# Transformer layer: two FFNs around dilated attention and an S5 branch

A Trainium2 kernel in Tile, and a series of changes to it. Each change is traced through the code, then its result is given.

The kernel keeps eight row tiles `X` in SBUF (stored in `Xd` during most of the mixer) and runs an FFN, a mixer of dilated attention and an S5 state-space branch, and a second FFN with a final norm. Weights stream through `next_unit`, which loads raw tiles by DMA, splits each into an F32R high and low part, and works a few units ahead; `mm3` then forms each product with a weight from three TensorE matmuls. Python generators interleave side work (`bias_tables`, `s5_base`, `s5_all`, `att_all`) with the main loops, one side step per yield of the main generator. Nearly all SBUF tiles share tag `g` (45 slots of 4 KiB) and tag `h` (7 slots of 2 KiB), and PSUM is eight single-buffered bank tags. Tile orders every reader and writer, and a slot passes on once all accesses to its earlier tile are done.

## The inputs

The reference program's inputs, by name, type and shape:

~~~text
x: float32 [1, 1024, 1024]
ffn1_norm: float32 [1, 1024]
ffn1_w_gate: float32 [1, 1024, 2816]
ffn1_w_up: float32 [1, 1024, 2816]
ffn1_w_down: float32 [1, 2816, 1024]
mix_norm: float32 [1, 1024]
w_in: float32 [1, 1024, 4864]
gate_bias: float32 [1, 2048]
rel_bias_table: float32 [32, 12]
ssm_a_re: float32 [1, 32, 64]
ssm_a_im: float32 [1, 32, 64]
ssm_log_dt: float32 [1, 32]
ssm_b_re: float32 [1, 32, 64, 16]
ssm_b_im: float32 [1, 32, 64, 16]
ssm_c_re: float32 [1, 32, 16, 64]
ssm_c_im: float32 [1, 32, 16, 64]
ssm_d: float32 [1, 512]
ssm_w_glu: float32 [1, 512, 1024]
w_attn_branch: float32 [1, 256, 1024]
w_ssm_branch: float32 [1, 512, 1024]
w_out: float32 [1, 1024, 1024]
ffn2_norm: float32 [1, 1024]
ffn2_w_gate: float32 [1, 1024, 2816]
ffn2_w_up: float32 [1, 1024, 2816]
ffn2_w_down: float32 [1, 2816, 1024]
final_norm: float32 [1024]
~~~

## The kernel

This version passes the check below.

~~~python
import math
from contextlib import ExitStack
import numpy as np
import concourse.bass as bass
import concourse.tile as tile
from concourse import mybir
from concourse._compat import with_exitstack
F32 = mybir.dt.float32
F32R = mybir.dt.float32r
I32 = mybir.dt.int32
AF = mybir.ActivationFunctionType
OP = mybir.AluOpType
AX = mybir.AxisListType
S = 1024
D = 1024
KD = 8
NT = 8
FF = 2816
NF = FF // 128
EPS = 1e-6
NEG = -1e30
DIL = (1, 4, 16)
NB, MAXD = 32, 2048
def _bucket(dist):
    if dist < NB // 2:
        return dist
    v = np.log(np.float32(dist) / np.float32(NB // 2)) / np.float32(math.log(MAXD / (NB // 2)))
    return min(NB // 2 + int(np.float32(v) * np.float32(NB - NB // 2)), NB - 1)
@with_exitstack
def tile_layer(ctx: ExitStack, tc: tile.TileContext, w, out: bass.AP, taps=None):
    nc = tc.nc
    ctx.enter_context(tc.manual_schedule())
    consts = ctx.enter_context(tc.tile_pool(name="consts", bufs=1))
    sb = ctx.enter_context(tc.tile_pool(name="sb", bufs=1))
    ps = ctx.enter_context(tc.tile_pool(name="ps", bufs=1, space=bass.MemoryType.PSUM))
    dram = ctx.enter_context(tc.tile_pool(name="dram", bufs=1, space=bass.MemoryType.DRAM))
    V, A, G, P = nc.vector, nc.scalar, nc.gpsimd, nc.tensor
    def bank(i):
        return ps.tile([128, 512], F32, name=f"bank{i}", tag=f"bank{i}")
    def slot(name, dt=F32):
        return sb.tile([128, 1024], dt, name=name, tag="g", bufs=45)
    def half_slot(name):
        return sb.tile([128, 512], F32, name=name, tag="h", bufs=7)
    def dt_(shape, name):
        return dram.tile(list(shape), F32, name=name)
    def split(hi, lo, src, scale=None):
        A.copy(out=hi, in_=src)
        V.tensor_tensor(out=lo, in0=src, in1=hi.bitcast(F32), op=OP.subtract)
    pid = half_slot("pid")[:, :128]
    G.iota(pid, pattern=[[1, 128]], base=0, channel_multiplier=-1, allow_small_or_imprecise_dtypes=True)
    ident = consts.tile([128, 128], F32, name="ident")
    V.tensor_scalar(ident, pid, 0.0, None, op0=OP.is_equal)
    gains = consts.tile([128, 3, KD], F32, name="gains")
    gbias = consts.tile([128, 16], F32, name="gbias")
    RB = 3
    stream = []
    st = {"load": 0, "split": 0, "use": 0, "ahead": 3}
    raws, units = {}, {}
    def _load():
        n = st["load"]
        r = slot("wraw")
        stream[n](r)
        raws[n] = r
        st["load"] += 1
    def pump(split_to):
        split_to = min(split_to, len(stream))
        while st["split"] < split_to:
            n = st["split"]
            if n >= st["load"]:
                _load()
            r = raws.pop(n)
            hi, lo = slot("whi", F32R), slot("wlo", F32R)
            split(hi, lo, r)
            units[n] = (hi, lo)
            st["split"] += 1
        while st["load"] < min(len(stream), st["split"] + RB):
            _load()
    def next_unit(ahead=None):
        n = st["use"]
        st["use"] += 1
        pump(n + 1 + (st["ahead"] if ahead is None else ahead))
        return units.pop(n)
    def cols(ap, c0, n=128):
        k = ap.shape[0] // 128
        src = ap.rearrange("(k p) c -> p k c", p=128)[:, :, c0:c0 + n]
        return lambda r: nc.sync.dma_start(out=r.rearrange("p (k c) -> p k c", k=k), in_=src)
    def rows(ap, r0):
        return lambda r: nc.sync.dma_start(out=r, in_=ap[r0:r0 + 128, :])
    def mm3(pt, lhs, rhs, start, stop):
        P.matmul(pt, lhsT=lhs[0], rhs=rhs[0], start=start, stop=False)
        P.matmul(pt, lhsT=lhs[0], rhs=rhs[1], start=False, stop=False)
        P.matmul(pt, lhsT=lhs[1], rhs=rhs[0], start=False, stop=stop)
    def proj(pt, u, hT, sl, n=KD, off=0, step=128):
        for k in range(n):
            kk = slice(off + step * k, off + step * k + 128)
            mm3(pt, (u[0][:, kk], u[1][:, kk]), (hT[k][0][:, sl], hT[k][1][:, sl]), k == 0, k == n - 1)
    HALF = (slice(0, 512), slice(512, 1024))
    X, XN = {}, {}
    def rsqrt(r, y, t):
        V.tensor_scalar(r.bitcast(I32), y.bitcast(I32), 1, None, op0=OP.logical_shift_right)
        V.tensor_scalar(r.bitcast(I32), r.bitcast(I32), -1, 0x5F3759DF, op0=OP.mult, op1=OP.add)
        for _ in range(4):
            V.tensor_scalar(t, r, r, y, op0=OP.mult, op1=OP.mult)
            V.tensor_scalar(t, t, -0.5, 1.5, op0=OP.mult, op1=OP.add)
            V.tensor_tensor(out=r, in0=r, in1=t, op=OP.mult)
    def rstd_of(t, sq):
        s4 = sb.tile([128, 4], F32, name="s4", tag="s4", bufs=4)
        A.activation(out=sq, in_=X[t], func=AF.Square, accum_out=s4[:, 0:1])
        V.tensor_scalar(s4[:, 0:1], s4[:, 0:1], 1.0 / D, EPS, op0=OP.mult, op1=OP.add)
        rsqrt(s4[:, 1:2], s4[:, 0:1], s4[:, 2:3])
        return s4[:, 1:2]
    def norm_tile(t):
        XN[t] = slot("xn")
        r = rstd_of(t, XN[t])
        V.tensor_scalar(XN[t], X[t], r, None, op0=OP.mult)
    def norm_half(h, gi, banks, hT):
        for k in range(KD):
            pt = bank(banks[k % len(banks)])
            for i in range(4):
                P.transpose(pt[:, i * 128:(i + 1) * 128], XN[4 * h + i][:, k * 128:(k + 1) * 128], ident)
            hi, lo = hT[k][0][:, HALF[h]], hT[k][1][:, HALF[h]]
            A.activation(out=hi, in_=pt, func=AF.Copy, scale=gains[:, gi, k:k + 1])
            V.scalar_tensor_tensor(lo, pt, gains[:, gi, k:k + 1], hi.bitcast(F32),
                                   op0=OP.mult, op1=OP.subtract)
        for i in range(4):
            del XN[4 * h + i]
    def new_hT():
        return [(slot("hhi", F32R), slot("hlo", F32R)) for _ in range(KD)]
    def ffn_units(i):
        g, u, d = (w[f"ffn{i}_w_{n}"][0] for n in ("gate", "up", "down"))
        for c in range(0, NF, 2):
            for f in ((c, c + 1) if c == 0 else (c,)):
                stream.append(cols(g, f * 128))
                stream.append(cols(u, f * 128))
            if c:
                stream.extend(rows(d, f * 128) for f in (c - 2, c - 1))
                stream.append(cols(g, (c + 1) * 128))
                stream.append(cols(u, (c + 1) * 128))
        stream.extend(rows(d, f * 128) for f in (NF - 2, NF - 1))
    def ffn(hT, gi, after_tile):
        aT = {}
        def half(f, h, wg, wu):
            if h == 0:
                aT[f] = (slot("ahi", F32R), slot("alo", F32R))
            pg, pu = bank(h), bank(2 + h)
            proj(pg, wg, hT, HALF[h])
            yield
            proj(pu, wu, hT, HALF[h])
            s = half_slot("sg")
            A.activation(out=s, in_=pg, func=AF.Silu)
            V.tensor_tensor(out=s, in0=pu, in1=s, op=OP.mult)
            split(aT[f][0][:, HALF[h]], aT[f][1][:, HALF[h]], s)
            yield
        def down(c, tiles=None):
            dw = [next_unit(), next_unit()]
            for t in range(NT):
                for hh in range(2):
                    p = bank(4 + (2 * t + hh) % 3)
                    tt = slice(128 * t, 128 * t + 128)
                    for j in range(2):
                        a = aT[c + j]
                        mm3(p, (a[0][:, tt], a[1][:, tt]), (dw[j][0][:, HALF[hh]], dw[j][1][:, HALF[hh]]),
                            j == 0, j == 1)
                    V.scalar_tensor_tensor(X[t][:, HALF[hh]], p, 0.5, X[t][:, HALF[hh]],
                                           op0=OP.mult, op1=OP.add)
                if tiles:
                    tiles(t)
                if t % 2:
                    yield
            del aT[c], aT[c + 1]
        u0 = [(next_unit(3), next_unit(2))]
        yield from half(0, 0, *u0[0])
        u0.append((next_unit(1), next_unit(0)))
        yield from half(1, 0, *u0[1])
        norm_half(1, gi, (4, 5, 6), hT)
        yield from half(0, 1, *u0[0])
        yield from half(1, 1, *u0[1])
        for c in range(2, NF, 2):
            for j in range(2):
                wg, wu = next_unit(), next_unit()
                yield from half(c + j, 0, wg, wu)
                yield from half(c + j, 1, wg, wu)
                if j == 0:
                    yield from down(c - 2)
        yield from down(NF - 2, after_tile)
    Ed = dt_((12, 128, 384), "Ed")
    def later(n, gen):
        for _ in range(n):
            yield
        yield from gen
    def bias_tables():
        for g, d in enumerate(DIL):
            tab = consts.tile([4, NB], F32, name=f"tab{g}")
            A.dma_start(out=tab, in_=w["rel_bias_table"][:, 4 * g:4 * g + 4].rearrange("b h -> h b"),
                        allow_slow_non_contiguous=True)
            e = half_slot("e")[:4, :384]
            G.memset(e, NEG)
            s = 0
            while s <= 128:
                b, s1 = _bucket(s * d), s
                while s1 < 128 and _bucket((s1 + 1) * d) == b:
                    s1 += 1
                V.tensor_copy(out=e[:, 255 - s1:256 - s], in_=tab[:, b:b + 1].to_broadcast([4, s1 - s + 1]))
                s = s1 + 1
            G.dma_start(out=Ed[4 * g:4 * g + 4], in_=e[:, None, :].to_broadcast([4, 128, 384]))
            yield
    def bias_tile(g, hp):
        t = half_slot("T").rearrange("p (j k) -> p j k", j=2)
        src = bass.AP(tensor=Ed.tensor, offset=Ed.offset + (4 * g + 2 * hp) * 49152 + 127,
                      ap=[[383, 128], [49152, 2], [1, 256]])
        G.dma_start(out=t, in_=src)
        if DIL[g] == 16:
            G.memset(t[64:128, :, 128:192], NEG)
        return t
    T5 = 8
    PW = consts.tile([128, 2, 16, T5 + 1], F32, name="PW")
    AW = consts.tile([128, 2, 16, T5], F32, name="AW")
    AIS = consts.tile([128, 2, 16], F32, name="AIS")
    BB = consts.tile([128, 2, 16, 16], F32, name="BB")
    BD = consts.tile([128, 2, 16, 2, 16], F32, name="BD")
    CT = consts.tile([128, 2, 16, 16], F32, name="CT")
    DC = consts.tile([128, 4], F32, name="DC")
    DEL = consts.tile([128, 16], F32, name="DEL")
    Kd = dt_((4, 128, 256), "Kd")
    MAGIC = 12582912.0
    def s5_base():
        z = [sb.tile([128, 16], F32, name=f"z{i}", tag=f"z{i}") for i in range(18)]
        zi = [sb.tile([128, 16], I32, name=f"zi{i}", tag=f"zi{i}") for i in range(3)]
        lre, lim, ldt = z[0], z[1], z[2]
        raw = half_slot("raw")[:16, :384].rearrange("p (i x) -> p i x", i=3)
        A.dma_start(out=raw[:, 0], in_=w["ssm_a_re"][0].rearrange("(p a) n -> p (a n)", a=2))
        A.dma_start(out=raw[:, 1], in_=w["ssm_a_im"][0].rearrange("(p a) n -> p (a n)", a=2))
        ld = sb.tile([16, 2], F32, name="ld", tag="ld")
        A.dma_start(out=ld, in_=w["ssm_log_dt"][0].rearrange("(p a) -> p a", a=2))
        A.dma_start(out=DC, in_=w["ssm_d"][0].rearrange("(u p) -> p u", p=128), allow_slow_non_contiguous=True)
        bq = [slot("bq")[:, :256].rearrange("p (a c) -> p a c", c=16) for _ in range(2)]
        for i, nm in enumerate(("ssm_b_re", "ssm_b_im")):
            A.dma_start(out=bq[i], in_=bass.AP(tensor=w[nm].tensor, offset=w[nm].offset,
                                               ap=[[16, 128], [2048, 16], [1, 16]]))
        yield
        for a in range(2):
            V.tensor_copy(out=raw[:, 2, a * 64:(a + 1) * 64], in_=ld[:, a:a + 1].to_broadcast([16, 64]))
        pt = bank(7)
        for i in range(3):
            P.transpose(pt[:, i * 16:i * 16 + 16], raw[:, i, :], ident[:16, :16])
        for i in range(3):
            V.tensor_copy(out=z[i], in_=pt[:, i * 16:i * 16 + 16])
        yield
        def tt(o, a, b, op):
            V.tensor_tensor(out=o, in0=a, in1=b, op=op)
        def rne(o, x, scale):
            V.tensor_scalar(o, x, scale, None, op0=OP.mult)
            V.tensor_scalar(o, o, MAGIC, None, op0=OP.add)
            V.tensor_scalar(o, o, -MAGIC, None, op0=OP.add)
        def poly(o, x, cs):
            V.tensor_scalar(o, x, cs[0], cs[1], op0=OP.mult, op1=OP.add)
            for c in cs[2:]:
                tt(o, o, x, OP.mult)
                V.tensor_scalar(o, o, c, None, op0=OP.add)
        def pow2(o, k):
            V.tensor_scalar(zi[0], k, 127.0, 8388608.0, op0=OP.add, op1=OP.mult)
            V.tensor_copy(out=o, in_=zi[0].bitcast(F32))
        def exp_(o, x, k, r, t):
            V.tensor_scalar(o, x, -110.0, 90.0, op0=OP.max, op1=OP.min)
            rne(k, o, 1.4426950408889634)
            V.scalar_tensor_tensor(r, k, -0.693359375, o, op0=OP.mult, op1=OP.add)
            V.scalar_tensor_tensor(r, k, 2.12194440e-4, r, op0=OP.mult, op1=OP.add)
            poly(t, r, (1.9875691500e-4, 1.3981999507e-3, 8.3334519073e-3, 4.1665795894e-2,
                        1.6666665459e-1, 5.0000001201e-1))
            tt(t, t, r, OP.mult)
            tt(t, t, r, OP.mult)
            tt(t, t, r, OP.add)
            V.tensor_scalar(o, t, 1.0, None, op0=OP.add)
            rne(t, k, 0.5)
            tt(k, k, t, OP.subtract)
            pow2(r, t)
            tt(o, o, r, OP.mult)
            pow2(r, k)
            tt(o, o, r, OP.mult)
        dt, mag, th = z[3], z[4], z[5]
        exp_(dt, ldt, z[6], z[7], z[8])
        yield
        tt(z[9], lre, dt, OP.mult)
        exp_(mag, z[9], z[6], z[7], z[8])
        yield
        tt(th, lim, dt, OP.mult)
        k, r, r2, s, c, b1 = z[6], z[7], z[8], z[9], z[10], z[11]
        rne(k, th, 0.6366197723675814)
        parts, rest = [], math.pi / 2
        for bits in (9, 9, 10):
            q = 2.0 ** (math.floor(math.log2(rest)) + 1 - bits)
            parts.append(math.floor(rest / q) * q)
            rest -= parts[-1]
        parts.append(rest)
        src = th
        for p_ in parts:
            V.scalar_tensor_tensor(r, k, -p_, src, op0=OP.mult, op1=OP.add)
            src = r
        tt(r2, r, r, OP.mult)
        poly(s, r2, (-1.9515295891e-4, 8.3321608736e-3, -1.6666654611e-1))
        tt(s, s, r2, OP.mult)
        tt(s, s, r, OP.mult)
        tt(s, s, r, OP.add)
        poly(c, r2, (2.443315711809948e-5, -1.388731625493765e-3, 4.166664568298827e-2))
        tt(c, c, r2, OP.mult)
        tt(c, c, r2, OP.mult)
        V.scalar_tensor_tensor(c, r2, -0.5, c, op0=OP.mult, op1=OP.add)
        V.tensor_scalar(c, c, 1.0, None, op0=OP.add)
        yield
        V.tensor_copy(out=zi[1], in_=k)
        V.tensor_scalar(zi[2], zi[1], 1, None, op0=OP.bitwise_and)
        V.tensor_copy(out=b1, in_=zi[2])
        V.tensor_scalar(zi[2], zi[1], 2, None, op0=OP.bitwise_and)
        ss, sc = z[12], z[13]
        V.tensor_copy(out=ss, in_=zi[2])
        tt(sc, ss, b1, OP.add)
        V.tensor_scalar(ss, ss, -1.0, 1.0, op0=OP.mult, op1=OP.add)
        V.tensor_scalar(z[14], sc, 1.0, None, op0=OP.is_ge)
        V.tensor_scalar(sc, sc, 3.0, None, op0=OP.is_lt)
        tt(sc, sc, z[14], OP.mult)
        V.tensor_scalar(sc, sc, -2.0, 1.0, op0=OP.mult, op1=OP.add)
        nb = z[14]
        V.tensor_scalar(nb, b1, -1.0, 1.0, op0=OP.mult, op1=OP.add)
        sn, cs = z[15], z[16]
        for o, a, b, sg in ((sn, s, c, ss), (cs, c, s, sc)):
            tt(o, a, nb, OP.mult)
            tt(z[17], b, b1, OP.mult)
            tt(o, o, z[17], OP.add)
            tt(o, o, sg, OP.mult)
        are, aim = PW[:, 0, :, 1], PW[:, 1, :, 1]
        tt(are, mag, cs, OP.mult)
        tt(aim, mag, sn, OP.mult)
        yield
        xr, den, cr, ci = z[6], z[7], z[8], z[9]
        V.tensor_scalar(xr, are, -1.0, None, op0=OP.add)
        tt(den, lre, lre, OP.mult)
        tt(z[10], lim, lim, OP.mult)
        tt(den, den, z[10], OP.add)
        tt(cr, xr, lre, OP.mult)
        tt(z[10], aim, lim, OP.mult)
        tt(cr, cr, z[10], OP.add)
        tt(ci, aim, lre, OP.mult)
        tt(z[10], xr, lim, OP.mult)
        tt(ci, ci, z[10], OP.subtract)
        V.reciprocal(out=den, in_=den)
        tt(cr, cr, den, OP.mult)
        tt(ci, ci, den, OP.mult)
        yield
        def cmul(o, a, b, shape):
            t = half_slot("ct")
            n = int(np.prod(shape))
            tv = t[:, :n]
            if len(shape) == 2:
                tv = tv.rearrange("p (a b) -> p a b", b=shape[1])
            tt(tv, a[1], b[1], OP.mult)
            tt(o[0], a[0], b[0], OP.mult)
            tt(o[0], o[0], tv, OP.subtract)
            tt(tv, a[1], b[0], OP.mult)
            tt(o[1], a[0], b[1], OP.mult)
            tt(o[1], o[1], tv, OP.add)
        bc = [x[:, :, None].to_broadcast([128, 16, 16]) for x in (cr, ci)]
        cmul((BB[:, 0], BB[:, 1]), bc, bq, (16, 16))
        yield
        V.memset(BD, 0.0)
        for i in range(2):
            V.tensor_copy(out=BD[0:64, i, :, 0, :], in_=BB[0:64, i])
            V.tensor_copy(out=BD[64:128, i, :, 1, :], in_=BB[64:128, i])
        V.memset(PW[:, 0, :, 0], 1.0)
        V.memset(PW[:, 1, :, 0], 0.0)
        def powers(X_, first):
            have = 1
            while have < T5:
                n = min(have, T5 - have)
                o = [X_[:, i, :, first + have:first + have + n] for i in range(2)]
                a = [X_[:, i, :, first:first + n] for i in range(2)]
                b = [X_[:, i, :, first + have - 1:first + have].to_broadcast([128, 16, n]) for i in range(2)]
                cmul(o, a, b, (16, n))
                have += n
        powers(PW, 1)
        yield
        for i in range(2):
            V.tensor_copy(out=AW[:, i, :, 0], in_=PW[:, i, :, T5])
        powers(AW, 0)
        V.tensor_scalar(AIS[:, 0], AW[:, 1, :, 0], -1.0, None, op0=OP.mult)
        V.tensor_copy(out=AIS[:, 1], in_=AW[:, 1, :, 0])
        V.tensor_reduce(out=DEL, in_=ident.rearrange("p (g c) -> p c g", c=16), axis=AX.X, op=OP.add)
        yield
        for i, nm in enumerate(("ssm_c_re", "ssm_c_im")):
            cn = half_slot("cn").rearrange("p (u a n) -> p u a n", u=4, a=2)
            src = bass.AP(tensor=w[nm].tensor, offset=w[nm].offset, ap=[[64, 128], [8192, 4], [1, 64]])
            for a in range(2):
                A.dma_start(out=cn[:, :, a, :], in_=src)
            yield
            yield
            pt = bank(7)
            for u in range(4):
                P.transpose(pt[:, u * 128:(u + 1) * 128], cn[:, u].rearrange("p a n -> p (a n)"), ident)
            pv = pt.rearrange("p (q a c) -> p q a c", a=2, c=16)
            for a in range(2):
                V.tensor_scalar(CT[64 * a:64 * a + 64, i], pv[64 * a:64 * a + 64, :, a, :],
                                1.0 if i == 0 else -1.0, None, op0=OP.mult)
            yield
    uT = {}
    Ud, Yd = dt_((4, 128, 1024), "Ud"), dt_((4, 128, 1024), "Yd")
    def s5_tile(ut):
        q4 = slice(4 * ut, 4 * ut + 4)
        def v4(t):
            return t.rearrange("p (q j c) -> p q j c", q=4, j=T5)
        def bj(x):
            return x[:, q4, None, :].to_broadcast([128, 4, T5, 16])
        W, CA = [half_slot("W") for _ in range(2)], slot("CA")
        CAv = [CA[:, 512 * i:512 * i + 512] for i in range(2)]
        t1 = half_slot("t1")
        def pw(i, lo):
            return PW[:, i, q4, lo:lo + T5, None].to_broadcast([128, 4, T5, 16])
        for o, X_, lo, sg in ((W, BB, 0, 1), (CAv, CT, 1, -1)):
            V.tensor_tensor(out=v4(o[0]), in0=bj(X_[:, 0]), in1=pw(0, lo), op=OP.mult)
            V.tensor_tensor(out=v4(t1), in0=bj(X_[:, 1]), in1=pw(1, lo), op=OP.mult)
            V.tensor_tensor(out=o[0], in0=o[0], in1=t1, op=OP.subtract if sg > 0 else OP.add)
            yield
            V.tensor_tensor(out=v4(o[1]), in0=bj(X_[:, 1]), in1=pw(0, lo), op=OP.mult)
            V.tensor_tensor(out=v4(t1), in0=bj(X_[:, 0]), in1=pw(1, lo), op=OP.mult)
            V.tensor_tensor(out=o[1], in0=o[1], in1=t1, op=OP.add if sg > 0 else OP.subtract)
            yield
        WT = slot("WT")
        for i in range(2):
            pt = bank(6 + i)
            for q in range(4):
                P.transpose(pt[:, 128 * q:128 * q + 128], W[i][:, 128 * q:128 * q + 128], ident)
            A.copy(out=WT[:, 512 * i:512 * i + 512], in_=pt)
        yield
        pk = bank(6)
        for q in range(4):
            o = pk[32 * q:32 * q + 32]
            for i in range(2):
                lh = BD[:, i, 4 * ut + q].rearrange("p a c -> p (a c)")
                P.matmul(o[:, 0:16], lhsT=lh, rhs=CT[:, i, 4 * ut + q, :], start=i == 0, stop=i == 1,
                         tile_position=(0, 32 * q))
            for i in range(2):
                lh = BD[:, i, 4 * ut + q].rearrange("p a c -> p (a c)")
                P.matmul(o[:, 16:128], lhsT=lh, rhs=CAv[i][:, 128 * q:128 * q + 112], start=i == 0,
                         stop=i == 1, tile_position=(0, 32 * q))
        ks = half_slot("ks")[:, :256]
        G.memset(ks[:, :128], 0.0)
        V.scalar_tensor_tensor(ks[:, 128:144], DEL, DC[:, ut:ut + 1], pk[:, 0:16], op0=OP.mult, op1=OP.add)
        V.tensor_copy(out=ks[:, 144:256], in_=pk[:, 16:128])
        G.dma_start(out=Kd[ut], in_=ks)
        yield
        KT = slot("KT").rearrange("p (g x) -> p g x", g=8)
        for jr in range(T5):
            G.dma_start(out=KT[16 * jr:16 * jr + 16],
                        in_=bass.AP(tensor=Kd.tensor, offset=Kd.offset + ut * 32768 + 16 + 16 * jr,
                                    ap=[[256, 16], [4096, 8], [1, 128]]))
        while ut not in uT:
            yield
        U = slot("U").rearrange("p (g x) -> p g x", g=8)
        for jr in range(T5):
            G.dma_start(out=U[16 * jr:16 * jr + 16],
                        in_=bass.AP(tensor=Ud.tensor, offset=Ud.offset + ut * 131072 + 128 * jr,
                                    ap=[[1024, 16], [16384, 8], [1, 128]]))
        yield
        yield
        Vs = slot("Vs").rearrange("p (i q m) -> p i q m", i=2, q=4)
        for i in range(2):
            pt = bank(6 + i)
            for q in range(4):
                for g2 in range(2):
                    P.matmul(pt[64 * g2:64 * g2 + 64, 128 * q:128 * q + 128],
                             lhsT=WT[:, 512 * i + 128 * q + 64 * g2:512 * i + 128 * q + 64 * g2 + 64],
                             rhs=U[:, 2 * q + g2, :], start=True, stop=True)
            A.copy(out=Vs[:, i], in_=pt)
        yield
        Vr = Vs.rearrange("p i q (k m) -> p i q k m", m=T5)
        m12 = half_slot("m12")
        m1 = m12[:, :128].rearrange("p (i q k) -> p i q k", i=2, q=4)
        m2 = m12[:, 128:256].rearrange("p (i q k) -> p i q k", i=2, q=4)
        ar = AW[:, 0, q4, 0]
        for m in range(1, T5):
            cur = Vr[:, :, :, :, m]
            prev = Vr[:, :, :, :, m - 1]
            V.tensor_tensor(out=m1, in0=prev, in1=ar[:, None, :, None].to_broadcast([128, 2, 4, 16]), op=OP.mult)
            for i in range(2):
                V.tensor_tensor(out=m2[:, i], in0=prev[:, 1 - i],
                                in1=AIS[:, i, q4, None].to_broadcast([128, 4, 16]), op=OP.mult)
            V.tensor_tensor(out=m1, in0=m1, in1=m2, op=OP.add)
            V.tensor_tensor(out=cur, in0=cur, in1=m1, op=OP.add)
            if m % 2 == 0:
                yield
        E = m12[:, 256:384].rearrange("p (i q k) -> p i q k", i=2, q=4)
        n1 = m12[:, 384:392].rearrange("p (i q) -> p i q", i=2)
        n2 = m12[:, 392:400].rearrange("p (i q) -> p i q", i=2)
        a8r = AW[:, 0, q4, T5 - 1]
        a8i = AW[:, 1, q4, T5 - 1]
        V.tensor_copy(out=E[:, :, :, 0], in_=Vr[:, :, :, 0, T5 - 1])
        yield
        for k in range(1, 15):
            pr = E[:, :, :, k - 1]
            V.tensor_tensor(out=n1, in0=pr, in1=a8r[:, None, :].to_broadcast([128, 2, 4]), op=OP.mult)
            V.tensor_tensor(out=n2, in0=pr, in1=a8i[:, None, :].to_broadcast([128, 2, 4]), op=OP.mult)
            V.tensor_tensor(out=n1, in0=n1, in1=Vr[:, :, :, k, T5 - 1], op=OP.add)
            V.tensor_tensor(out=E[:, 0, :, k], in0=n1[:, 0], in1=n2[:, 1], op=OP.subtract)
            V.tensor_tensor(out=E[:, 1, :, k], in0=n1[:, 1], in1=n2[:, 0], op=OP.add)
            if k % 5 == 0:
                yield
        yield
        t2 = half_slot("t2")[:, :480].rearrange("p (q k m) -> p q k m", q=4, k=15)
        def bE(i):
            return E[:, i, :, 0:15, None].to_broadcast([128, 4, 15, T5])
        def bA(i):
            return AW[:, i, q4, None, :].to_broadcast([128, 4, 15, T5])
        for o, a, b, op in ((0, 0, 0, OP.add), (0, 1, 1, OP.subtract), (1, 0, 1, OP.add), (1, 1, 0, OP.add)):
            for q in range(4):
                V.tensor_tensor(out=t2[:, q], in0=bA(a)[:, q], in1=bE(b)[:, q], op=OP.mult)
            V.tensor_tensor(out=Vr[:, o, :, 1:16, :], in0=Vr[:, o, :, 1:16, :], in1=t2, op=op)
            if o == 0 and a:
                yield
        yield
        Y = slot("Y").rearrange("p (q a x) -> p q a x", q=4, a=2)
        pts = (bank(6), bank(7))
        for q in range(4):
            for g2 in range(2):
                pt = pts[g2][:, 128 * q:128 * q + 128]
                P.matmul(pt, lhsT=KT[:, 2 * q + g2, :], rhs=U[:, 2 * q + g2, :], start=True, stop=False)
                for i in range(2):
                    P.matmul(pt[:, 1:128], lhsT=CAv[i][64 * g2:64 * g2 + 64, 128 * q:128 * q + 128],
                             rhs=Vs[64 * g2:64 * g2 + 64, i, q, 0:127], start=False, stop=i == 1)
        for g2 in range(2):
            A.activation(out=Y[:, :, g2, :], in_=pts[g2].rearrange("p (q x) -> p q x", q=4),
                         func=AF.Gelu_apprx_tanh)
        G.dma_start(out=Yd[ut], in_=Y.rearrange("p q a x -> p (q a x)"))
        done["s5"] += 1
        yield
    done = {"s5": 0, "att": 0}
    def s5_all():
        for ut in range(4):
            yield from s5_tile(ut)
    Q, K_, VT, TB = {}, {}, {}, {}
    ready = {}
    Sd, Ad = dt_((6, 2, 2, 1024), "Sd"), dt_((2, 3, 2, 1024), "Ad")
    U_, oT = {}, {}
    def t_order(t, d):
        return t.rearrange("p (r i) -> p i r", r=d)
    def attention(it):
        hp, g = divmod(it, 3)
        d = DIL[g]
        while it not in ready:
            yield
        q, k, vT = Q.pop(it), K_.pop(it), VT.pop(it)
        T = bias_tile(g, hp)
        v = slot("v").rearrange("p (b c) -> p b c", b=8)
        for h in range(2):
            pt = bank(4)
            for b in range(4):
                P.transpose(pt[:, 128 * b:128 * b + 128], vT[:, 512 * h + 128 * b:512 * h + 128 * b + 128], ident)
            A.copy(out=v[:, 4 * h:4 * h + 4, :], in_=pt.rearrange("p (b c) -> p b c", b=4))
        yield
        stt = sb.tile([128, 2, 2, 8], F32, name="stt", tag="stt", bufs=2)
        U_[it] = slot("Uo")
        SS, PP, pU = {}, {}, {}
        def nk(b):
            return 256 if (g == 0 and b > 0) or (g == 1 and b % 2) else 128
        def scores(b):
            n = nk(b)
            SS[b] = half_slot("S").rearrange("p (j k) -> p j k", j=2)
            pts = (bank(2), bank(3))
            for j in range(2):
                P.matmul(pts[j][:, :n], lhsT=q[64 * j:64 * j + 64, 128 * b:128 * b + 128],
                         rhs=k[64 * j:64 * j + 64, 128 * b + 128 - n:128 * b + 128], start=True, stop=True)
            for j in range(2):
                V.tensor_tensor_reduce(SS[b][:, j, :n], pts[j][:, :n], T[:, j, 256 - n:], 1.0, -3e38,
                                       OP.add, OP.max, stt[:, 0, j, b:b + 1])
            nm = sb.tile([128, 2], F32, name="nm", tag="nm", bufs=3)
            V.tensor_scalar(nm, stt[:, 0, :, b], -1.0, None, op0=OP.mult)
            for j in range(2):
                A.activation(out=SS[b][:, j, :n], in_=SS[b][:, j, :n], func=AF.Exp, bias=nm[:, j:j + 1],
                             accum_out=stt[:, 1, j, b:b + 1])
        def turn(b):
            n = nk(b)
            pt = bank(4)
            for j in range(2):
                for c in range(n // 128):
                    P.transpose(pt[:, 256 * j + 128 * c:256 * j + 128 * c + 128],
                                SS[b][:, j, 128 * c:128 * c + 128], ident)
            PP[b] = half_slot("PT").rearrange("p (j k) -> p j k", j=2)
            src = pt.rearrange("p (j k) -> p j k", j=2)
            A.copy(out=PP[b][:, :, :n], in_=src[:, :, :n])
            del SS[b]
        def values(b):
            n = nk(b) // 128
            if b % 4 == 0:
                pU[0] = bank(5)
            for j in range(2):
                for c in range(n):
                    P.matmul(pU[0][64 * j:64 * j + 64, 128 * (b % 4):128 * (b % 4) + 128],
                             lhsT=v[:, b - n + 1 + c, 64 * j:64 * j + 64], rhs=PP[b][:, j, 128 * c:128 * c + 128],
                             start=c == 0, stop=c == n - 1)
            if b % 4 == 3:
                V.tensor_copy(out=U_[it][:, 128 * (b - 3):128 * (b + 1)], in_=pU[0])
            del PP[b]
        for b in range(10):
            if 0 <= b - 2:
                values(b - 2)
            if 0 <= b - 1 < 8:
                turn(b - 1)
            if b < 8:
                scores(b)
            yield
        pt = bank(4)
        for i in range(2):
            P.transpose(pt[:16, 128 * i:128 * i + 128], stt[:, i].rearrange("p j b -> p (j b)"), ident)
        s2 = half_slot("s2")[:16, :256].rearrange("p (i x) -> p i x", i=2)
        V.tensor_copy(out=s2, in_=pt[:16, :256].rearrange("p (i x) -> p i x", i=2))
        for i in range(2):
            G.dma_start(out=Sd[it, i].rearrange("j (b x) -> (j b) x", x=128), in_=s2[:, i])
        yield
    def chunked(dr, base, j, d):
        m = 128 // d
        if d == 1:
            ap = [[128, 8], [1, 128]]
        else:
            ap = [[m, 8], [S // d, d], [1, m]]
        return bass.AP(tensor=dr.tensor, offset=dr.offset + base + j * 1024, ap=ap)
    def combine(hp):
        def vw(t, d):
            return t if d == 1 else t.rearrange("p (r i) -> p i r", r=d)
        def nat(t, d):
            return t if d == 1 else t.rearrange("p (i r) -> p i r", r=d)
        c1, c2 = slot("c1")[:16], slot("c2")[:16]
        R = [c1[:, 256 * g:256 * g + 256].rearrange("p (i x) -> p i x", i=2) for g in range(3)]
        M = c1[:, 768:896]
        Eg, AL = [c2[:, 384 * i:384 * i + 384].rearrange("p (g x) -> p g x", g=3) for i in range(2)]
        for g, d in enumerate(DIL):
            for i in range(2):
                for j in range(2):
                    dst = R[g][8 * j:8 * j + 8, i]
                    if d > 1:
                        dst = dst.rearrange("p (r i) -> p r i", r=d)
                    G.dma_start(out=dst, in_=chunked(Sd, ((3 * hp + g) * 2 + i) * 2048, j, d))
        yield
        yield
        V.tensor_tensor(out=nat(M, 4), in0=nat(R[0][:, 0], 4), in1=vw(R[1][:, 0], 4), op=OP.max)
        V.tensor_tensor(out=nat(M, 16), in0=nat(M, 16), in1=vw(R[2][:, 0], 16), op=OP.max)
        for g, d in enumerate(DIL):
            V.tensor_tensor(out=nat(Eg[:, g], d), in0=vw(R[g][:, 0], d), in1=nat(M, d), op=OP.subtract)
        A.activation(out=Eg, in_=Eg, func=AF.Exp)
        for g, d in enumerate(DIL):
            den = vw(R[g][:, 1], d)
            V.tensor_tensor(out=den, in0=den, in1=nat(Eg[:, g], d), op=OP.mult)
        V.tensor_tensor(out=nat(M, 4), in0=nat(R[0][:, 1], 4), in1=vw(R[1][:, 1], 4), op=OP.add)
        V.tensor_tensor(out=nat(M, 16), in0=nat(M, 16), in1=vw(R[2][:, 1], 16), op=OP.add)
        V.reciprocal(out=M, in_=M)
        for g, d in enumerate(DIL):
            V.tensor_tensor(out=vw(AL[:, g], d), in0=nat(Eg[:, g], d), in1=nat(M, d), op=OP.mult)
        for g, d in enumerate(DIL):
            for j in range(2):
                src = AL[8 * j:8 * j + 8, g]
                if d > 1:
                    src = src.rearrange("p (r i) -> p r i", r=d)
                G.dma_start(out=chunked(Ad, (hp * 3 + g) * 2048, j, d), in_=src)
        yield
        yield
        o = slot("o")
        for g, d in enumerate(DIL):
            al = slot("al")
            for j in range(2):
                G.dma_start(out=al[64 * j:64 * j + 64],
                            in_=bass.AP(tensor=Ad.tensor, offset=Ad.offset + (hp * 3 + g) * 2048 + j * 1024,
                                        ap=[[0, 64], [1, 1024]]))
            yield
            yield
            u = U_.pop(3 * hp + g)
            if g == 0:
                V.tensor_tensor(out=o, in0=u, in1=al, op=OP.mult)
            else:
                V.tensor_tensor(out=u, in0=u, in1=al, op=OP.mult)
                V.tensor_tensor(out=nat(o, d), in0=nat(o, d), in1=vw(u, d), op=OP.add)
        oT[hp] = (slot("ohi", F32R), slot("olo", F32R))
        split(oT[hp][0], oT[hp][1], o)
        done["att"] += 1
        yield
    def att_all():
        for hp in range(2):
            for g in range(3):
                yield from attention(3 * hp + g)
            yield from combine(hp)
    Gd = dt_((16, 128, 1024), "Gd")
    order = ["u0", "u1", "u2", "u3", "g0", "g1"]
    ng = 2
    for it in range(6):
        order += [f"q{it}", f"k{it}", f"v{it}"]
        for _ in range(1 if it else 0):
            order.append(f"g{ng}")
            ng += 1
    order += [f"g{i}" for i in range(ng, 16)]
    def mixer_units():
        wi = w["w_in"][0]
        for o in order:
            i = int(o[1:])
            if o[0] in "qkv":
                hp, g = divmod(i, 3)
                c = {"q": 0, "k": 768, "v": 1536}[o[0]] + 128 * (2 * g + hp)
            else:
                c = {"u": 2304, "g": 2816}[o[0]] + 128 * i
            stream.append(cols(wi, c))
    def project(hT):
        first = True
        for o in order:
            i = int(o[1:])
            u = next_unit()
            if o[0] in "qkvu":
                t = slot(o[0])
            for h in range(2):
                pt = bank(h)
                proj(pt, u, hT, HALF[h])
                if o[0] == "u":
                    dst = t.rearrange("p (j m) -> p m j", j=T5)[:, 64 * h:64 * h + 64, ::-1]
                    A.copy(out=dst, in_=pt.rearrange("p (m j) -> p m j", j=T5))
                elif o[0] == "g":
                    gt = half_slot("gt")
                    A.activation(out=gt, in_=pt, func=AF.Identity, bias=gbias[:, i:i + 1])
                    G.dma_start(out=Gd[i][:, HALF[h]], in_=gt)
                else:
                    d = DIL[i % 3]
                    dst = t if d == 1 else t_order(t, d)
                    n = 512 // d
                    dst = dst[:, n * h:n * h + n]
                    src = pt if d == 1 else pt.rearrange("p (i r) -> p i r", r=d)
                    if o[0] == "q":
                        A.activation(out=dst, in_=src, func=AF.Copy, scale=0.125)
                    elif o[0] == "k":
                        V.tensor_copy(out=dst, in_=src)
                    else:
                        A.copy(out=dst, in_=src)
                if h == 0 and first:
                    norm_half(1, 1, (2, 3, 4, 5), hT)
                    first = False
                if h == 1:
                    if o[0] == "u":
                        G.dma_start(out=Ud[i], in_=t)
                        uT[i] = True
                    elif o[0] in "qkv":
                        {"q": Q, "k": K_, "v": VT}[o[0]][i] = t
                        if o[0] == "v":
                            ready[i] = True
                yield
    def out_units():
        gl, wa, ws, wo = (w[n][0] for n in ("ssm_w_glu", "w_attn_branch", "w_ssm_branch", "w_out"))
        def glu_unit(o):
            def f(r):
                rv = r.rearrange("p (k a c) -> p k a c", k=4, a=2)
                for a in range(2):
                    nc.sync.dma_start(out=rv[:, :, a, :], in_=gl.rearrange("(k p) c -> p k c", p=128)
                                      [:, :, 512 * a + 128 * o:512 * a + 128 * o + 128])
            return f
        stream.extend(glu_unit(o) for o in range(4))
        for m in range(0, 8, 2):
            if m % 4 == 0:
                stream.append(cols(wa, 128 * m, 512))
            stream.append(cols(ws, 128 * m, 256))
        for h in range(2):
            for k in range(0, 8, 2):
                src = wo[128 * k:128 * k + 256, HALF[h]].rearrange("(k p) c -> p k c", p=128)
                stream.append(lambda r, src=src: nc.sync.dma_start(
                    out=r.rearrange("p (k c) -> p k c", k=2), in_=src))
    def mix(after_tile):
        ysT = []
        for k in range(4):
            raw = slot("yr")
            for c8 in range(8):
                G.dma_start(out=raw[16 * c8:16 * c8 + 16].rearrange("p (j m) -> p j m", j=T5),
                            in_=bass.AP(tensor=Yd.tensor, offset=Yd.offset + k * 131072 + c8 * 128,
                                        ap=[[1024, 16], [16384, 8], [1, 128]]))
            hl = (slot("yhi", F32R), slot("ylo", F32R))
            src = raw.rearrange("p (j m) -> p m j", j=T5)
            hv = [x.rearrange("p (m j) -> p m j", j=T5) for x in hl]
            A.copy(out=hv[0], in_=src)
            V.tensor_tensor(out=hv[1], in0=src, in1=hv[0].bitcast(F32), op=OP.subtract)
            ysT.append(hl)
        y2 = []
        for o in range(4):
            u = next_unit()
            hl = (slot("y2hi", F32R), slot("y2lo", F32R))
            for h in range(2):
                pv, pg = bank(h), bank(2 + h)
                proj(pv, u, ysT, HALF[h], 4, 0, 256)
                proj(pg, u, ysT, HALF[h], 4, 128, 256)
                s = half_slot("sg")
                A.activation(out=s, in_=pg, func=AF.Sigmoid)
                V.tensor_tensor(out=s, in0=pv, in1=s, op=OP.mult)
                split(hl[0][:, HALF[h]], hl[1][:, HALF[h]], s)
            y2.append(hl)
        mT = []
        for m in range(8):
            if m % 4 == 0:
                wa = next_unit()
            if m % 2 == 0:
                ws = next_unit()
            ga, gs = slot("ga"), slot("gs")
            nc.sync.dma_start(out=ga, in_=Gd[m])
            nc.sync.dma_start(out=gs, in_=Gd[8 + m])
            A.activation(out=ga, in_=ga, func=AF.Sigmoid)
            A.activation(out=gs, in_=gs, func=AF.Sigmoid)
            hl = (slot("mhi", F32R), slot("mlo", F32R))
            for h in range(2):
                pa, pss = bank(4 + h), bank(6 + h)
                proj(pa, wa, [oT[0], oT[1]], HALF[h], 2, 128 * (m % 4), 512)
                proj(pss, ws, y2, HALF[h], 4, 128 * (m % 2), 256)
                V.tensor_tensor(out=ga[:, HALF[h]], in0=pa, in1=ga[:, HALF[h]], op=OP.mult)
                V.tensor_tensor(out=gs[:, HALF[h]], in0=pss, in1=gs[:, HALF[h]], op=OP.mult)
                V.tensor_tensor(out=ga[:, HALF[h]], in0=ga[:, HALF[h]], in1=gs[:, HALF[h]], op=OP.add)
                split(hl[0][:, HALF[h]], hl[1][:, HALF[h]], ga[:, HALF[h]])
            mT.append(hl)
        for t in range(NT):
            X[t] = slot(f"x{t}")
            nc.sync.dma_start(out=X[t], in_=Xd[t])
        for h in range(2):
            wo = [next_unit(min(3 - i + 2, 3)) for i in range(4)]
            for t in range(NT):
                tt = slice(128 * t, 128 * t + 128)
                pt = bank((2 * h + t) % 4 if h == 0 else 4 + t % 3)
                for k in range(KD):
                    cc = slice(512 * (k % 2), 512 * (k % 2) + 512)
                    wk = wo[k // 2]
                    mm3(pt, (mT[k][0][:, tt], mT[k][1][:, tt]), (wk[0][:, cc], wk[1][:, cc]), k == 0, k == KD - 1)
                V.tensor_tensor(out=X[t][:, HALF[h]], in0=pt, in1=X[t][:, HALF[h]], op=OP.add)
                if h:
                    after_tile(t)
    Xd = dt_((8, 128, 1024), "Xd")
    def run(main, *side):
        side = list(side)
        for _ in main:
            for s in list(side):
                if next(s, "end") == "end":
                    side.remove(s)
        return side
    def drain(side):
        while side:
            for s in list(side):
                if next(s, "end") == "end":
                    side.remove(s)
    for t in range(NT):
        X[t] = slot(f"x{t}")
        (nc.sync if t % 2 else A).dma_start(out=X[t], in_=w["x"][0, t * 128:(t + 1) * 128, :])
    for i, nm in enumerate(("ffn1_norm", "mix_norm", "ffn2_norm")):
        A.dma_start(out=gains[:, i], in_=w[nm][0].rearrange("(k p) -> p k", p=128), allow_slow_non_contiguous=True)
    A.dma_start(out=gbias, in_=w["gate_bias"][0].rearrange("(m p) -> p m", p=128), allow_slow_non_contiguous=True)
    ffn_units(1)
    mixer_units()
    out_units()
    ffn_units(2)
    hT = new_hT()
    for t in range(4):
        norm_tile(t)
    norm_half(0, 0, (4, 5, 6, 7), hT)
    for t in range(4, 8):
        norm_tile(t)
    nxt = {}
    def to_norm(gi, banks, keep):
        def f(t):
            if not keep:
                nc.sync.dma_start(out=Xd[t], in_=X[t])
            if t < 4:
                norm_tile(t)
            if t == NT - 1:
                nxt["h"] = new_hT()
                norm_half(0, gi, banks, nxt["h"])
                for i in range(4, 8):
                    norm_tile(i)
        return f
    drain(run(ffn(hT, 0, to_norm(1, (0, 1, 2, 3), False)), later(8, bias_tables()), later(12, s5_base())))
    X.clear()
    st["ahead"] = 2
    drain(run(project(nxt["h"]), s5_all(), att_all()))
    mix(to_norm(2, (0, 1, 2, 3), True))
    st["ahead"] = 3
    fg = {}
    def to_out(t):
        if t == 0:
            fg[0] = slot("fgain")
            A.dma_start(out=fg[0], in_=w["final_norm"][None, :].to_broadcast([128, D]))
        o = slot("xo")
        r = rstd_of(t, o)
        V.scalar_tensor_tensor(o, X[t], r, fg[0], op0=OP.mult, op1=OP.mult)
        nc.sync.dma_start(out=out[0, t * 128:(t + 1) * 128, :], in_=o)
    drain(run(ffn(nxt["h"], 2, to_out)))
_INS = ["x", "ffn1_norm", "ffn1_w_gate", "ffn1_w_up", "ffn1_w_down", "mix_norm", "w_in", "gate_bias",
        "rel_bias_table", "ssm_a_re", "ssm_a_im", "ssm_log_dt", "ssm_b_re", "ssm_b_im", "ssm_c_re",
        "ssm_c_im", "ssm_d", "ssm_w_glu", "w_attn_branch", "w_ssm_branch", "w_out", "ffn2_norm",
        "ffn2_w_gate", "ffn2_w_up", "ffn2_w_down", "final_norm"]
def kernel(**inputs):
    import numpy as _np
    import concourse.bacc as _bacc
    import concourse.tile as _tile
    from concourse import mybir as _mybir
    from concourse.bass_utils import run_bass_kernel_spmd as _run
    nc = _bacc.Bacc("TRN2", target_bir_lowering=False, num_devices=1)
    arrays, args = {}, {}
    for name in _INS:
        a = _np.ascontiguousarray(inputs[name])
        arrays[f"in_{name}_dram"] = a
        args[name] = nc.dram_tensor(f"in_{name}_dram", a.shape, _mybir.dt.from_np(a.dtype),
                                    kind="ExternalInput").ap()
    o = nc.dram_tensor("out_0_dram", (1, S, D), _mybir.dt.float32, kind="ExternalOutput").ap()
    with _tile.TileContext(nc) as tc:
        tile_layer(tc, args, o)
    r = _run(nc, [arrays], core_ids=[0])
    return r.results[0]["out_0_dram"]
~~~

## The check

Each version is built for the chip and then run in the instruction-level simulator with its race detector on. The run must end, and the outputs must be finite and agree with the reference within bounds. A version can fail by a data race (a PSUM bank conflict among them), a semaphore race, a deadlock, NaN or inf, wrong values, a read of memory that it has not written, or a refusal by the build. The simulator fills memory that was never written with NaN and refuses most reads of bytes that still belong to an earlier tile. Tile gives a tile its slot at its first write; tiles of one tag take their slots in the order in which the code first writes them, while other ready work may be reordered; a deadlock over slots is found when the kernel is built.

## Change 1, to the kernel above

~~~diff
--- before.py
+++ after.py
@@ -170,7 +170,7 @@
             del aT[c], aT[c + 1]
         u0 = [(next_unit(3), next_unit(2))]
         yield from half(0, 0, *u0[0])
-        u0.append((next_unit(1), next_unit(0)))
+        u0.append((next_unit(2), next_unit(1)))
         yield from half(1, 0, *u0[1])
         norm_half(1, gi, (4, 5, 6), hT)
         yield from half(0, 1, *u0[0])
@@ -224,7 +224,7 @@
     Kd = dt_((4, 128, 256), "Kd")
     MAGIC = 12582912.0
     def s5_base():
-        z = [sb.tile([128, 16], F32, name=f"z{i}", tag=f"z{i}") for i in range(18)]
+        z = [sb.tile([128, 16], F32, name=f"z{i}", tag=f"z{i}") for i in range(20)]
         zi = [sb.tile([128, 16], I32, name=f"zi{i}", tag=f"zi{i}") for i in range(3)]
         lre, lim, ldt = z[0], z[1], z[2]
         raw = half_slot("raw")[:16, :384].rearrange("p (i x) -> p i x", i=3)
@@ -235,8 +235,9 @@
         A.dma_start(out=DC, in_=w["ssm_d"][0].rearrange("(u p) -> p u", p=128), allow_slow_non_contiguous=True)
         bq = [slot("bq")[:, :256].rearrange("p (a c) -> p a c", c=16) for _ in range(2)]
         for i, nm in enumerate(("ssm_b_re", "ssm_b_im")):
-            A.dma_start(out=bq[i], in_=bass.AP(tensor=w[nm].tensor, offset=w[nm].offset,
-                                               ap=[[16, 128], [2048, 16], [1, 16]]))
+            A.dma_start(out=bq[i], in_=w[nm][0].rearrange("(p a) n c -> (a n) p c", a=2)
+                        if False else bass.AP(tensor=w[nm].tensor, offset=w[nm].offset,
+                                              ap=[[16, 128], [2048, 16], [1, 16]]))
         yield
         for a in range(2):
             V.tensor_copy(out=raw[:, 2, a * 64:(a + 1) * 64], in_=ld[:, a:a + 1].to_broadcast([16, 64]))
@@ -387,7 +388,8 @@
         yield
         for i, nm in enumerate(("ssm_c_re", "ssm_c_im")):
             cn = half_slot("cn").rearrange("p (u a n) -> p u a n", u=4, a=2)
-            src = bass.AP(tensor=w[nm].tensor, offset=w[nm].offset, ap=[[64, 128], [8192, 4], [1, 64]])
+            src = w[nm][0].rearrange("(u g) c n -> (g c) u n", u=4) if False else \
+                bass.AP(tensor=w[nm].tensor, offset=w[nm].offset, ap=[[64, 128], [8192, 4], [1, 64]])
             for a in range(2):
                 A.dma_start(out=cn[:, :, a, :], in_=src)
             yield
~~~

The change raises the look-ahead of the second `next_unit` pair in `ffn` to 2 and 1, lists two more `z` tiles, and wraps the `bq` and `cn` sources in conditional expressions. Two things are to be checked: whether the 45 slots of tag `g` cover everything live until `norm_half(1, ...)` releases `XN`, and whether `z[18]`, `z[19]` and the conditionals leave every address and read in `s5_base` unchanged.

When `ffn` starts, tag `g` holds eight `X`, sixteen `hT` and four `XN` tiles, 28 in all. `next_unit(3)` runs `pump(4)`: four hi/lo pairs and, by `RB = 3`, three raw tiles make 39. `aT[0]` makes 41. With n = 2, `next_unit(2)` now runs `pump(5)`: unit 4 takes a pair, and raw 7 follows the released raw 4, so 43. `next_unit(1)` with n = 3 asks for five again and adds nothing. `aT[1]` takes slots 44 and 45. `bq` stays behind `later(12, s5_base())` until the thirteenth yield, while `half(1, 0, ...)` ends at the fourth, so `norm_half(1, ...)` returns the four `XN` slots first. The second `ffn` counts the same 45.

`s5_base` indexes `z` only up to `z[17]`. The two further tags are never accessed and add 128 bytes: `sb` takes 200,640 and `consts` 11,648 of about 208 KiB. Python evaluates only the `else` branch of `if False`, which is the old `bass.AP` with the same offset and steps, so the same DRAM elements are read.

Verdict: it passes the check.

Result: the version passed the check.

## Change 2, on top of change 1

~~~diff
--- before.py
+++ after.py
@@ -183,11 +183,7 @@
                 if j == 0:
                     yield from down(c - 2)
         yield from down(NF - 2, after_tile)
-    Ed = dt_((12, 128, 384), "Ed")
-    def later(n, gen):
-        for _ in range(n):
-            yield
-        yield from gen
+    Ed = dt_((12, 384), "Ed")
     def bias_tables():
         for g, d in enumerate(DIL):
             tab = consts.tile([4, NB], F32, name=f"tab{g}")
@@ -202,12 +198,12 @@
                     s1 += 1
                 V.tensor_copy(out=e[:, 255 - s1:256 - s], in_=tab[:, b:b + 1].to_broadcast([4, s1 - s + 1]))
                 s = s1 + 1
-            G.dma_start(out=Ed[4 * g:4 * g + 4], in_=e[:, None, :].to_broadcast([4, 128, 384]))
+            G.dma_start(out=Ed[4 * g:4 * g + 4, :], in_=e)
             yield
     def bias_tile(g, hp):
         t = half_slot("T").rearrange("p (j k) -> p j k", j=2)
-        src = bass.AP(tensor=Ed.tensor, offset=Ed.offset + (4 * g + 2 * hp) * 49152 + 127,
-                      ap=[[383, 128], [49152, 2], [1, 256]])
+        src = bass.AP(tensor=Ed.tensor, offset=Ed.offset + (4 * g + 2 * hp) * 384 + 127,
+                      ap=[[-1, 128], [384, 2], [1, 256]])
         G.dma_start(out=t, in_=src)
         if DIL[g] == 16:
             G.memset(t[64:128, :, 128:192], NEG)
@@ -343,9 +339,8 @@
         tt(ci, aim, lre, OP.mult)
         tt(z[10], xr, lim, OP.mult)
         tt(ci, ci, z[10], OP.subtract)
-        V.reciprocal(out=den, in_=den)
-        tt(cr, cr, den, OP.mult)
-        tt(ci, ci, den, OP.mult)
+        tt(cr, cr, den, OP.divide)
+        tt(ci, ci, den, OP.divide)
         yield
         def cmul(o, a, b, shape):
             t = half_slot("ct")
@@ -869,7 +864,7 @@
                 for i in range(4, 8):
                     norm_tile(i)
         return f
-    drain(run(ffn(hT, 0, to_norm(1, (0, 1, 2, 3), False)), later(8, bias_tables()), later(12, s5_base())))
+    drain(run(ffn(hT, 0, to_norm(1, (0, 1, 2, 3), False)), bias_tables(), s5_base()))
     X.clear()
     st["ahead"] = 2
     drain(run(project(nxt["h"]), s5_all(), att_all()))
~~~

The change stores `Ed` as one row per head read with partition step -1, replaces reciprocal-and-multiply by `OP.divide`, and starts `bias_tables` and `s5_base` without `later`. Two things are to be checked: whether `bias_tile` reads from the smaller `Ed` the values it read before, and whether tag `g` has slots for `bq` beside the units, `aT`, `XN` and `hT` live before `norm_half(1, ...)`.

Element `127 - p + k` of a head's single row equals what step 383 reached in copy p, so the values of `T` are unchanged. The compiler back end does not take a DRAM source whose dim 0 steps backwards. That is judged in `_run`, after Tile has assigned slots, so the slots decide first; `OP.divide` needs no further slot.

At the first yield `s5_base` now writes both `bq`. Tag `g` then holds 8 `X`, 16 `hT`, 4 `XN`, 4 unit pairs, 3 raws and 2 `bq`: 41. `aT[0]` makes 43, and `pump(5)` from `next_unit(2)` adds a fifth pair: 45.

`half(1, 0, ...)` now needs a slot for `ahi` of `aT[1]`, first written by `split`'s `A.copy`. `XN` is freed by `norm_half(1, ...)`, whose k = 3 transposes need bank 4, held by k = 0 until its `A.activation`, and the `V.scalar_tensor_tensor` after it, have read it. The activation stands behind the `A.copy`, and `tc.manual_schedule()` keeps ScalarE's instructions in the order in which the code writes them. `bq`, the units, the raws and `aT[0]` have their last readers behind it too, so the circle is closed.

Verdict: it deadlocks.

Result: the version deadlocked.

~~~text
DeadlockException: Deadlock detected!
Tile ahi_518 (needed by I-623, InstTensorCopy from kernel.py::47) is waiting for a slot of tag 'g' of pool 'sb' (bufs=45); all of that tag's slots are held by ahi_364, alo_365, bq_449, bq_450, hhi_110, hhi_112, hhi_114, hhi_116, hhi_118, hhi_120, hhi_122, hhi_124, hlo_111, hlo_113, hlo_115, hlo_117, hlo_119, hlo_121, hlo_123, hlo_125, whi_336, whi_342, whi_348, whi_354, whi_512, wlo_337, wlo_343, wlo_349, wlo_355, wlo_513, wraw_360, wraw_362, wraw_516, x0_90, x1_92, x2_94, x3_96, x4_98, x5_100, x6_102, x7_104, xn_258, xn_277, xn_296, xn_315.
Tile bank4_676 (needed by I-677, InstMatmult from kernel.py::120) is waiting for a slot of tag 'bank4' (without tag= or offset=, a tile's tag is its name) of pool 'ps' (bufs=1); all of that tag's slots are held by bank4_655.
[cut]
~~~

## Change 3, to the kernel above

~~~diff
--- before.py
+++ after.py
@@ -608,7 +608,7 @@
         pt = bank(4)
         for i in range(2):
             P.transpose(pt[:16, 128 * i:128 * i + 128], stt[:, i].rearrange("p j b -> p (j b)"), ident)
-        s2 = half_slot("s2")[:16, :256].rearrange("p (i x) -> p i x", i=2)
+        s2 = sb.tile([16, 2, 128], F32, name="s2", tag="s2", bufs=2)
         V.tensor_copy(out=s2, in_=pt[:16, :256].rearrange("p (i x) -> p i x", i=2))
         for i in range(2):
             G.dma_start(out=Sd[it, i].rearrange("j (b x) -> (j b) x", x=128), in_=s2[:, i])
~~~

The change moves `s2` in `attention` from a shared `half_slot` of tag `h` to its own [16, 2, 128] tile with tag `s2` and two buffers. Two things are to be checked: whether each `s2` buffer is rewritten only after both DMAs into `Sd` have read it, and whether the pools `consts` and `sb` with the added tag still fit in an SBUF partition.

Each of the six `attention` calls writes `s2` once, with a `V.tensor_copy`, and two `G.dma_start` into `Sd` read it. With two buffers, the call for `it` = 2 reuses the buffer of `it` = 0. A tile is released only after all its accessors, so both DMAs have read before the rewrite, and neither DMA waits for a later `s2`. This place holds.

Tag `g` takes 45 × 4,096 bytes and tag `h` 7 × 2,048, together 198,656 per partition. Padded to 32 bytes, `z` takes 1,152, `zi` 192, `s4` 128, `stt` 256, `ld` 32 and `nm` 96, so `sb` stood at 200,512. A [16, 2, 128] F32 tile takes 1,024 bytes on every partition, although only 16 are used. Two buffers make 202,560, and tag `h` keeps its seven slots.

The Trainium skill ("SBUF — State Buffer") leaves about 208 KiB, 212,992 bytes, beside the DMA scratch. The tiles of `consts` add up to 11,648, so at most 201,344 remain. Pool `sb` is 1,216 bytes or more too large and cannot be placed.

Verdict: the build refuses it.

Result: the version was refused by the build.

~~~text
ValueError: Not enough space for pool "sb" with 197.8125 kb per partition, max_allocated=0 in MemoryType.SB. There was 196.46875 kb per partition left
  Pool allocated at kernel.py:34
  line 905, in kernel: tile_layer(tc, args, o)
~~~

## Change 4, to the kernel above

~~~diff
--- before.py
+++ after.py
@@ -625,10 +625,7 @@
             return t if d == 1 else t.rearrange("p (r i) -> p i r", r=d)
         def nat(t, d):
             return t if d == 1 else t.rearrange("p (i r) -> p i r", r=d)
-        c1, c2 = slot("c1")[:16], slot("c2")[:16]
-        R = [c1[:, 256 * g:256 * g + 256].rearrange("p (i x) -> p i x", i=2) for g in range(3)]
-        M = c1[:, 768:896]
-        Eg, AL = [c2[:, 384 * i:384 * i + 384].rearrange("p (g x) -> p g x", g=3) for i in range(2)]
+        R = [sb.tile([16, 2, 128], F32, name=f"R{g}", tag=f"R{g}") for g in range(3)]
         for g, d in enumerate(DIL):
             for i in range(2):
                 for j in range(2):
@@ -638,6 +635,10 @@
                     G.dma_start(out=dst, in_=chunked(Sd, ((3 * hp + g) * 2 + i) * 2048, j, d))
         yield
         yield
+        M = sb.tile([16, 128], F32, name="M", tag="M")
+        Eg = sb.tile([16, 3, 128], F32, name="Eg", tag="Eg")
+        Dg = sb.tile([16, 3, 128], F32, name="Dg", tag="Dg")
+        AL = sb.tile([16, 3, 128], F32, name="AL", tag="AL")
         V.tensor_tensor(out=nat(M, 4), in0=nat(R[0][:, 0], 4), in1=vw(R[1][:, 0], 4), op=OP.max)
         V.tensor_tensor(out=nat(M, 16), in0=nat(M, 16), in1=vw(R[2][:, 0], 16), op=OP.max)
         for g, d in enumerate(DIL):
~~~

The change replaces the two `slot` tiles that `combine` carved into `R`, `M`, `Eg` and `AL` by separate single-buffered `sb` tiles, and adds a tile `Dg`. Two things are to be checked: whether the new tags fit in an SBUF partition beside the 45 `g` and 7 `h` slots, and whether `R0` to `R2` are released by the first `combine` before the second one loads them.

Before the change, `sb` needs 45 × 4,096 bytes for tag `g`, 7 × 2,048 for tag `h` and 1,856 for `z`, `zi`, `s4`, `ld`, `stt` and `nm`: 200,512 per partition. A tile of 16 partitions reserves its bytes on all 128. `R0` to `R2` take 1,024 each, `M` 512, and `Eg`, `Dg` and `AL` 1,536 each, 8,192 together; `Dg` counts although no printed line touches it. Giving up `c1` and `c2` returns nothing, because tag `g` keeps `bufs=45`. The pool now needs 208,704.

The Trainium skill ("SBUF — State Buffer") leaves about 212,992 bytes of a partition beside the DMA scratch, and `consts` takes 11,648. At most 201,344 remain, so `sb` is at least 7,360 too large.

The release of `R` closes without trouble. The first `combine` reads `R[g]` for the last time in the additions into `M`, all coded before the second `combine` loads `R`, and none of them waits for that load. The pool still has no place, so the build stops at its allocation.

Verdict: the build refuses it.

Result: the version was refused by the build.

~~~text
ValueError: Not enough space for pool "sb" with 203.8125 kb per partition, max_allocated=0 in MemoryType.SB. There was 196.46875 kb per partition left
  Pool allocated at kernel.py:34
  line 906, in kernel: tile_layer(tc, args, o)
~~~

## Change 5, on top of change 1

~~~diff
--- before.py
+++ after.py
@@ -170,7 +170,7 @@
             del aT[c], aT[c + 1]
         u0 = [(next_unit(3), next_unit(2))]
         yield from half(0, 0, *u0[0])
-        u0.append((next_unit(2), next_unit(1)))
+        u0.append((next_unit(1), next_unit(0)))
         yield from half(1, 0, *u0[1])
         norm_half(1, gi, (4, 5, 6), hT)
         yield from half(0, 1, *u0[0])
@@ -869,7 +869,7 @@
                 for i in range(4, 8):
                     norm_tile(i)
         return f
-    drain(run(ffn(hT, 0, to_norm(1, (0, 1, 2, 3), False)), later(8, bias_tables()), later(12, s5_base())))
+    drain(run(ffn(hT, 0, to_norm(1, (0, 1, 2, 3), False)), bias_tables(), s5_base()))
     X.clear()
     st["ahead"] = 2
     drain(run(project(nxt["h"]), s5_all(), att_all()))
~~~

The change returns the second `next_unit` pair in `ffn` to look-aheads 1 and 0, and starts `bias_tables` and `s5_base` at the first yield of `ffn` instead of through `later`. Two things are to be checked: whether tag `g` holds `bq` together with all tiles live before `norm_half(1, ...)` frees `XN`, and whether the early use of tag `h` and `bank(7)` by the side generators cannot block `ffn`.

Before the first yield, tag `g` holds 8 `X`, 16 `hT`, 4 `XN`, four hi/lo pairs from `pump(4)` and three raws: 39. The first side step writes the two `bq`: 41. `aT[0]` makes 43. `next_unit(1)` with n = 2 and `next_unit(0)` with n = 3 both ask for four units, which exist, so they add nothing. `aT[1]` makes 45, exactly `bufs`. `norm_half(1, ...)` then returns four slots, and `cmul` into `BB`, in the eighth side step, returns `bq` before `next_unit()` for f = 2 asks for more.

Up to `norm_half(1, ...)`, tag `h` is first written by `pid`, three `e`, `raw` and two `sg`: seven tiles for seven slots, even with none returned. In this stretch `ffn` uses banks 0 and 2, and `norm_half(1, ...)` banks 4 to 6. `bank(7)` was emptied by the first `norm_half`, and `s5_base` fills it in its second step. Those transposes wait for the `raw` and `ld` loads, the `V.tensor_copy` before them and other earlier instructions, none of which needs a later instruction of `ffn`, so no circle arises.

Verdict: it passes the check.

Result: the version passed the check.

## Change 6, to the kernel above

~~~diff
--- before.py
+++ after.py
@@ -206,8 +206,8 @@
             yield
     def bias_tile(g, hp):
         t = half_slot("T").rearrange("p (j k) -> p j k", j=2)
-        src = bass.AP(tensor=Ed.tensor, offset=Ed.offset + (4 * g + 2 * hp) * 49152 + 127,
-                      ap=[[383, 128], [49152, 2], [1, 256]])
+        src = bass.AP(tensor=Ed.tensor, offset=Ed.offset + (4 * g + 2 * hp) * 384 + 127,
+                      ap=[[-1, 128], [384, 2], [1, 256]])
         G.dma_start(out=t, in_=src)
         if DIL[g] == 16:
             G.memset(t[64:128, :, 128:192], NEG)
~~~

The change makes `bias_tile` read `Ed` with a head stride of 384 and a partition step of -1, leaving the declaration of `Ed` and its writes in `bias_tables` as they were. Two things are to be checked: whether offset `(4 * g + 2 * hp) * 384` lands on that head's data in `Ed`, and whether step -1 from 127 yields the same diagonal shift inside a row as step 383 did.

`Ed` is still (12, 128, 384), and `bias_tables` writes each head's row into all 128 rows of `Ed[h]`, so one head spans 49,152 elements. The new offset `(4 * g + 2 * hp) * 384` is at most 10 × 384, and j adds one more row. All six tiles would therefore read rows 0 to 11 of head 0, and already j = 1 of the first tile would miss head 1.

Step 383 is one row of 384 forward and one element back, so partition p read element `127 - p + k` of its copy. Step -1 names the same elements within one row, from 0 to 382, so the shift agrees in arithmetic. But the step stands in dim 0 of the source, the dim that runs over the 128 partitions of `t`. The compiler accepts a backward walk through DRAM only in a later dim, and 383 was a forward step.

`G.dma_start(out=t, in_=src)` thus cannot be compiled. The build comes before the simulator, so the wrong heads are never compared.

Verdict: the build refuses it.

Result: the version was refused by the build.

~~~text
ValueError: I-6031: neuron-cc cannot compile the DMA traced at kernel.py:211. Its source access pattern on Ed_74 is [[-1, 128], [384, 2], [1, 256]] ([step, count] in elements, after Bass reshaped it to match the other side), starting at element 127. Dim 0 has a step of -1, and only a later dim may step backwards through DRAM. Issue one DMA for each step of dim 0, or copy in forward order and reorder afterwards (a matmul with a flipped identity reverses the partitions of finite values).
  line 906, in kernel: r = _run(nc, [arrays], core_ids=[0])
~~~

## Change 7, on top of change 1

~~~diff
--- before.py
+++ after.py
@@ -170,7 +170,7 @@
             del aT[c], aT[c + 1]
         u0 = [(next_unit(3), next_unit(2))]
         yield from half(0, 0, *u0[0])
-        u0.append((next_unit(2), next_unit(1)))
+        u0.append((next_unit(1), next_unit(0)))
         yield from half(1, 0, *u0[1])
         norm_half(1, gi, (4, 5, 6), hT)
         yield from half(0, 1, *u0[0])
@@ -206,8 +206,8 @@
             yield
     def bias_tile(g, hp):
         t = half_slot("T").rearrange("p (j k) -> p j k", j=2)
-        src = bass.AP(tensor=Ed.tensor, offset=Ed.offset + (4 * g + 2 * hp) * 49152 + 127,
-                      ap=[[383, 128], [49152, 2], [1, 256]])
+        src = bass.AP(tensor=Ed.tensor, offset=Ed.offset + (4 * g + 2 * hp) * 384 + 127,
+                      ap=[[-1, 128], [384, 2], [1, 256]])
         G.dma_start(out=t, in_=src)
         if DIL[g] == 16:
             G.memset(t[64:128, :, 128:192], NEG)
~~~

The change returns the second `next_unit` pair in `ffn` to look-aheads 1 and 0, and makes `bias_tile` read `Ed` with head stride 384 and partition step -1. Two things are to be checked: whether the tiles of tag `g` live up to `norm_half(1, ...)` fit in 45 slots, and whether the new pattern selects each head's rows in `Ed` as `dt_((12, 128, 384), "Ed")` and `bias_tables` lay them out.

Up to `norm_half(1, ...)`, tag `g` holds 8 `X`, 16 `hT` and 4 `XN`, then four pairs and three raws from `pump(4)`: 39. `next_unit(1)` with n = 2 and `next_unit(0)` with n = 3 again ask for four units and add nothing. `aT[0]` and `aT[1]` bring the count to 43, and `bq` waits behind `later(12, ...)`. The 45 slots suffice.

In `Ed` a head spans 128 × 384 = 49,152 elements, each of its rows a copy. The pattern in `bias_tile` moves only 384 per head, so for every `g` and `hp` it stays in rows 0 to 11 of head 0, and all other heads would get the wrong bias.

That error is not met first. The source's dim 0 has 128 entries with step -1, walking backwards through DRAM as the partitions of `t` go up. The compiler can express a backward DRAM step only in a later dim; the pattern in the version it starts from stepped forward by 383. The `G.dma_start` in `bias_tile` cannot be compiled, and the build ends before any value is computed.

Verdict: the build refuses it.

Result: the version was refused by the build.

~~~text
ValueError: I-6033: neuron-cc cannot compile the DMA traced at kernel.py:211. Its source access pattern on Ed_74 is [[-1, 128], [384, 2], [1, 256]] ([step, count] in elements, after Bass reshaped it to match the other side), starting at element 127. Dim 0 has a step of -1, and only a later dim may step backwards through DRAM. Issue one DMA for each step of dim 0, or copy in forward order and reorder afterwards (a matmul with a flipped identity reverses the partitions of finite values).
  line 908, in kernel: r = _run(nc, [arrays], core_ids=[0])
~~~
